# A change to a kernel

A Trainium2 kernel in raw Bass. Each change is traced through the code before it is run; then its result is given, and at the end why.

## The inputs

From the reference program:

~~~python
D_MODEL = 1024
BATCH = 1
SEQ = 256
DEPTH = 2
HEAD_DIM = 64
ROPE_THETA = 10000.0
EPS = 1e-6
Q_BLOCK = 128
A_HEADS = 4
MOBA_BLOCK = 256
MOBA_TOPK = 3
B_HEADS = 8
B_KV_HEADS = 2
WINDOW = 128
C_HEADS = 4
C_HALF = HEAD_DIM // 2
N_BRANCH = 3
D_FF = 2816
CONV_W = 3
A_W = A_HEADS * HEAD_DIM
B_QW = B_HEADS * HEAD_DIM
B_KVW = B_KV_HEADS * HEAD_DIM
C_W = C_HEADS * HEAD_DIM
IN_SIZES = (A_W, A_W, A_W, B_QW, B_KVW, B_KVW, C_W, C_W, C_W, N_BRANCH * D_MODEL)
IN_COLS = sum(IN_SIZES)
SPLIT_POINTS = tuple(np.cumsum(IN_SIZES)[:-1].tolist())
DEPTH_2 = 4
N_MIXERS = 3
RET_HEADS = 4
RET_DK = D_MODEL // RET_HEADS
RET_DV = 2 * RET_DK
RET_CHUNK = 128
GN_EPS = 1e-5
LRU_WIDTH = (5 * D_MODEL) // 4
LRU_BLOCKS = 10
LRU_BLOCK_DIM = LRU_WIDTH // LRU_BLOCKS
CONV_WIDTH = 4
LRU_C = 8.0
MLA_HEADS = 8
MLA_NOPE = 128
MLA_ROPE = 64
MLA_V = 128
MLA_Q_RANK = 384
MLA_KV_RANK = 256
ATTN_BLOCK = 128
D_FF_2 = 4 * D_MODEL
ROPE_BASE = 10000.0
LN_EPS = 1e-5
RMS_EPS = 1e-6
def setup_inputs(seed=0):
    out = dict(first_inputs(seed))
    for name, value in second_inputs(seed + 1).items():
        if name != "x":
            out[name + "_2"] = value
    return out
def setup_inputs(seed=0):
    import zlib
    import numpy as np
    out = dict(_drawn_inputs(seed))
    spreads = {}
    factors = {'qn_a': 8.0,
     'kn_a': 8.0,
     'qn_b': 8.0,
     'kn_b': 8.0,
     'sinks': 7.847,
     'qn_c': 4.759,
     'kn_c': 4.295,
     'subln': 4.365,
     'mlp_norm': 3.463,
     'conv_b': 5.791,
     'ret_gn_g_2': 8.0,
     'lru_conv_b_2': 8.0,
     'lru_b_a_2': 8.0,
     'lru_b_x_2': 8.0,
     'mla_q_norm_2': 8.0,
     'mla_kv_norm_2': 8.0,
     'mla_w_uq_2': 3.663}
    for name, (base, spread) in spreads.items():
        noise = np.random.default_rng([zlib.crc32(name.encode()), seed]).standard_normal(out[name].shape)
        drawn = base * np.exp(spread * noise) if base else spread * noise
        out[name] = __import__('jax').numpy.asarray(drawn.astype(out[name].dtype))
    for name, factor in factors.items():
        out[name] = (out[name] * factor).astype(out[name].dtype)
    return out
~~~

## The kernel

This version passes the check below. Parts that the changes do not touch are left out, as marked.

~~~python
from contextlib import ExitStack
import numpy as np
import concourse.bass as bass
from concourse import mybir
ALU = mybir.AluOpType
ACT = mybir.ActivationFunctionType
F32 = mybir.dt.float32
F32R = mybir.dt.float32r
I32 = mybir.dt.int32
AX = mybir.AxisListType.X
P = 128
S = 256
TT = S // P
D = 1024
# ... lines 15 to 17 left out
HD = 64
EPS = 1e-6
# ... lines 20 to 28 left out
FFT = FF // P
# ... lines 30 to 33 left out
MH, NOPE, ROPE, MV, QR, KVR = 8, 128, 64, 128, 384, 256
FF2 = 4096
NSLOT, SLOT = 5, 2048
AHEAD = 3
NBANK = 4
MAP = P + S
C_ID = 0
C_CAUSAL = C_ID + P
# ... lines 42 to 49 left out
PF_ATTN, PF_MLP, PF_CB, PF_CW = 0, 8, 16, 60
PF = 192
G_RET, G_LCW, G_LCB, G_BA, G_BX, G_LAM, G_QN, G_KN = 0, 32, 72, 82, 92, 102, 112, 115
G_ALL = 117
NORMS = 8
TAIL, HALVES = 3, 2
T_QA, T_KA, T_QB, T_KB, T_QC, T_KC, T_SUB = 0, 64, 128, 192, 256, 288, 320
# ... lines 57 to 61 left out
    causal = np.where(k <= q, 0.0, -1e30)
# ... lines 63 to 95 left out
        self.r, self.uses, self.fills, self.seq = r, uses, fills, seq
# ... lines 97 to 99 left out
        self.n, self.uses, self.fills = n, [0] * n, [0] * n
# ... lines 101 to 110 left out
def plan():
    slots, banks, tabs, his = Ring(NSLOT), Ring(NBANK), Ring(1), Ring(1)
    def rows(name, tt):
        for h in range(HALVES):
            banks.take(name, (tt, h))
            his.take(name, (tt, h))
    def bank(name, ns, hi=False):
        for n in ns:
            banks.take(name, n)
            if hi:
                his.take(name, n)
    def slot(name, ns, cols=SLOT, dmas=1):
        for n in ns:
            slots.take(name, n, weight=16 * dmas).cols = cols
    def head(name, weights, ns, out, keys, dmas=1):
        rows(name, 0)
        slot(weights, ns, dmas=dmas)
        bank(out, [keys[0]])
        rows(name, 1)
        bank(out, [keys[1]])
# ... lines 131 to 239 left out
    for c in range(6, 10):
        slot("lw", [c])
        bank("lw", [c])
    for g in range(2):
        his.take("lru", g)
    slot("lwo", range(5))
    layer_norm(2)
# ... lines 247 to 278 stand in the diff
    layer_norm(5)
    retention(1)
    layer_norm(6)
    mlp(3)
    layer_norm(7)
    return slots, banks, tabs, his
def build(nc, I, out):
    slots, banks, tabs, his = plan()
    with ExitStack() as ctx:
# ... lines 288 to 292 left out
        wlo = [sb(f"slot_lo_{r}", SLOT, dt=F32R) for r in range(NSLOT)]
        whi = [sb(f"slot_hi_{r}", SLOT, dt=F32R) for r in range(NSLOT)]
# ... lines 295 to 301 left out
        parg = sb("parg", G_ALL)
# ... lines 303 to 307 left out
        arena = sb("arena", 17408)
        zeros = sb("zeros", 512, dt=mybir.dt.bfloat16)
        bank = [ctx.enter_context(nc.psum_tensor(f"bank{r}", [P, 512], F32)) for r in range(NBANK)]
        acc = ctx.enter_context(nc.psum_tensor("acc", [P, TT, D], F32))
        def area(at, *shape):
            n = int(np.prod(shape))
            a = arena[:, at:at + n]
            if len(shape) == 2:
                return a.rearrange("p (a b) -> p a b", b=shape[1])
            if len(shape) == 3:
                return a.rearrange("p (a b c) -> p a b c", b=shape[1], c=shape[2])
            return a
        ident = con[:, C_ID:C_ID + P]
        causal = con[:, C_CAUSAL:C_CAUSAL + MAP]
        band = con[:, C_BAND:C_BAND + MAP]
        cosr, sinr, cos4, sin4 = (trig[:, i, :] for i in range(4))
# ... lines 324 to 346 left out
        rtm = area(4096, 4, 512)
        rv = area(6144, TT, 2048)
        rg = area(10240, 16, S)
        rsd = area(14336, RH, MAP)
        lu, lr, li, la, lth, lgt = (area(i * 2560, LT, S) for i in range(6))
        lwa = area(15360, LT, P)
        lwx = tab[:, 0:LW].rearrange("p (n e) -> p n e", e=P)
        mc = area(0, TT, 640)
        mcn = area(1280, TT, 640)
# ... lines 356 to 362 stand in the diff
        mkn = area(11008, 8, S)
        mv = area(13056, TT, D)
        mtm = area(3072, 4, 512)
        y2 = xn
        def parts(i, at, j, jat, *shape):
            n = int(np.prod(shape))
            return [spl[k][:, c:c + n].rearrange("p (a b) -> p a b", b=shape[-1]) if len(shape) == 2 else
                    spl[k][:, c:c + n].rearrange("p (a b c) -> p a b c", b=shape[1], c=shape[2])
                    for k, c in ((i, at), (j, jat))]
        hT = parts(0, 0, 0, 2048, DT, S)
        yT1 = parts(1, 0, 1, 2048, DT, S)
        mrgs = parts(0, 0, 0, 2048, DT, S)
# ... lines 375 to 381 stand in the diff
        slot_full = [sem(f"slot_full{r}") for r in range(NSLOT)]
        slot_hi = [sem(f"slot_hi{r}") for r in range(NSLOT)]
        slot_lo = [sem(f"slot_lo{r}") for r in range(NSLOT)]
        slot_free = [sem(f"slot_free{r}") for r in range(NSLOT)]
        bank_full = [sem(f"bank_full{r}") for r in range(NBANK)]
        bank_read = [sem(f"bank_read{r}") for r in range(NBANK)]
# ... lines 388 to 393 left out
        V = {n: sem(n) for n in names}
        block = ctx.enter_context(nc.Block())
        def full(eng, u):
            eng.wait_ge(bank_full[u.r], u.uses + 1)
# ... lines 398 to 404 left out
            def ahead(self, u):
                self.upto(u.seq + AHEAD)
        def evacuated(eng, u):
            eng.wait_ge(bank_read[u.r], u.uses + 2)
        @block.sync
        def _(sp):
            def load(u, *moves):
                sp.wait_ge(slot_free[u.r], u.uses + 1)
                for dst, src in moves:
                    sp.dma_start(dst, src).then_inc(slot_full[u.r], 16)
            def columns(w, c, n=256, k=8):
                def at(r):
                    return (raw[r][:, 0:k * n].rearrange("p (k n) -> p k n", n=n),
                            w[:, c:c + n].rearrange("(k p) n -> p k n", p=P))
                return at
            def half(w, c, i, n=512, to=0):
                def at(r):
                    return (raw[r][:, :].rearrange("p (k n) -> p k n", n=512)[:, :, to:to + n],
                            w[i * 512:(i + 1) * 512, c:c + n].rearrange("(k p) n -> p k n", p=P))
                return at
            def rows(w, c):
                def at(r):
                    return (raw[r][:, :].rearrange("p (k n) -> p k n", n=D),
                            w[c:c + 2 * P, :].rearrange("(k p) n -> p k n", p=P))
                return at
            def put(u, *what):
                load(u, *(w(u.r) for w in what))
# ... lines 432 to 436 left out
            for L in range(DEPTH):
                def of(name):
                    return I[name][L]
# ... lines 440 to 504 left out
            def retention(n):
# ... lines 506 to 515 left out
                sp.wait_ge(V["tab_free"], u.uses + 1)
                sp.dma_start(tab[:, 0:RH * MAP], I["decay"]).then_inc(V["tab_full"], 16)
# ... lines 518 to 527 left out
            for c in range(2, 5):
                put(slots["lw", c], columns(I["lru_w_in_2"][0], LW + c * 256))
                if c == 2:
                    sp.wait_ge(V["tab_free"], tabs["lg", 0].uses + 1)
# ... lines 532 to 534 left out
            for c in range(6, 10):
                put(slots["lw", c], columns(I["lru_w_in_2"][0], (c - 5) * 256))
            for c in range(5):
                if c == 1:
                    layer_norm(2)
                put(slots["lwo", c], rows(I["lru_w_o_2"][0], c * 256))
            mlp(1)
            def part(u, per, at, w, c, n):
                k = w.shape[0] // P
# ... lines 544 to 552 stand in the diff
                c0, c1 = (2 * i) * (NOPE + ROPE), (2 * i + 1) * (NOPE + ROPE)
                load(u, part(u, 384, 0, w, c0, NOPE), part(u, 384, NOPE, w, c1, NOPE),
                     part(u, 384, 2 * NOPE, w, c0 + NOPE, ROPE), part(u, 384, 2 * NOPE + ROPE, w, c1 + NOPE, ROPE))
            for g in range(2):
                put(slots["mukv", g], columns(I["mla_w_ukv_2"][0], g * D, D, 2))
            for c in range(4):
                put(slots["mwo", c], rows(I["mla_w_o_2"][0], c * 256))
# ... lines 560 to 562 left out
            for tt in range(TT):
                for h in range(HALVES):
                    sp.wait_ge(V["out_ready"], HALVES * tt + h + 1)
                    c = slice(h * 512, (h + 1) * 512)
                    sp.dma_start(out[0, tt * P:(tt + 1) * P, c], x[:, tt, c]).then_inc(V["stored"], 16)
            sp.wait_ge(V["stored"], TT * HALVES * 16)
        @block.tensor
        def _(pe):
            done = []
            def mm(o, w, m, start=True, stop=True, inc=None, transpose=False):
                if transpose:
                    i = nc.tensor.transpose(o, w, ident)
                else:
                    i = nc.tensor.matmul(o, w, m, start=start, stop=stop)
                if inc is not None:
                    i.then_inc(inc, 1)
                elif done:
                    i.then_inc(done.pop(0), 1)
            def product(o, ws, ms, start, stop, inc=None):
                for i, (a, b) in enumerate(((0, 0), (0, 1), (1, 0))):
                    mm(o, ws(a), ms(b), start and i == 0, stop and i == 2, inc if i == 2 else None)
            def freed(u):
                done.append(slot_free[u.r])
            def flush():
                while done:
                    pe.drain().then_inc(done.pop(0), 1)
            def wait(sem, value):
                flush()
                pe.wait_ge(sem, value)
            def arrived(u):
                pe.wait_ge(slot_lo[u.r], u.uses + 1)
# ... lines 594 to 597 left out
            def open_bank(u):
                pe.wait_ge(bank_read[u.r], u.uses + 1)
                return bank[u.r], bank_full[u.r]
            def token_rows(u, o, tt, end=None, fresh=()):
                w, n = wide(u.r), 256
                for k in range(DT):
                    if fresh and k % 4 == 0:
                        evacuated(pe, fresh[k // 4])
                    product(o[:, tt * n:(tt + 1) * n], lambda i: hT[i][:, k, tt * P:(tt + 1) * P],
                            lambda i: w[i][:, k, 0:n], k == 0, k == DT - 1, end if k == DT - 1 else None)
            def token_major(u, b):
                arrived(u)
                o, end = open_bank(b)
                for tt in range(TT):
                    token_rows(u, o, tt, end if tt == TT - 1 else None)
                freed(u)
# ... lines 614 to 618 left out
            def token_pair(us, bs):
                opened = [open_bank(b) for b in bs]
# ... lines 621 to 625 left out
            def rows_turned(name, src, tt, ready, count):
                flush()
                for h in range(HALVES):
                    pe.wait_ge(ready, count + HALVES * tt + h + 1)
# ... lines 630 to 634 left out
            def head(name, turned, us, bs):
                for tt in range(TT):
                    if tt:
                        turned(1)
                    o, end = open_bank(bs[tt])
                    for i, u in enumerate(us):
                        if tt == 0:
                            arrived(u)
# ... lines 643 to 662 stand in the diff
                for tt in range(TT):
                    evacuated(pe, banks[name, tt])
                    for j in range(2):
                        mm(o[:, j * S + tt * P:j * S + (tt + 1) * P], back[:, tt, i * S + j * P:i * S + (j + 1) * P], None,
                           inc=end if (j, tt) == (1, 1) else None, transpose=True)
            def feature_major(o, end, w, h):
                for j in range(2):
                    for k in range(DT):
                        product(o[:, j * S:(j + 1) * S], lambda i: w[i][:, k, j * P:(j + 1) * P],
# ... lines 672 to 677 left out
            def transposes(b, src, f, nf=2):
                o, end = open_bank(b)
                for j in range(nf):
                    for tt in range(TT):
                        mm(o[:, j * S + tt * P:j * S + (tt + 1) * P], src[:, tt, (f + j) * P:(f + j + 1) * P], None,
                           inc=end if (j, tt) == (nf - 1, TT - 1) else None, transpose=True)
# ... lines 684 to 695 left out
            def tail(us, lhs, ready, turned):
                for tt in range(TT):
                    for i, u in enumerate(us):
                        last = i == TAIL - 1
# ... lines 700 to 706 left out
            def project(name, n, lhs, ready, turned):
                def of(c):
                    return lambda i: lhs[i][:, 2 * c:2 * c + 2, :]
                for c in range(n - TAIL):
                    ready(c)
                    accumulate(slots[name, c], of(c), c == 0)
                flush()
                tail([slots[name, c] for c in range(n - TAIL, n)], [of(c) for c in range(n - TAIL, n)],
                     lambda i: ready(n - TAIL + i), turned)
# ... lines 716 to 728 left out
            def in_sbuf(name, keys=range(4)):
                flush()
                for u in {banks[name, k].r: banks[name, k] for k in keys}.values():
                    evacuated(pe, u)
# ... lines 733 to 756 left out
            def ln_turned(n):
                return lambda tt: rows_turned(f"ln{n}", x, tt, V["ln_scaled"], 4 * n)
# ... lines 759 to 887 left out
            def retention(n):
# ... lines 889 to 891 left out
                if n == 0:
                    wait(V["grows_loaded"], 8 * 16)
# ... lines 894 to 899 left out
                wait(V["rot_out"], (8, 19)[n])
# ... lines 901 to 919 left out
                project(k + "wo", 8, ryT, lambda c: pe.wait_ge(V["ry_ready"], 8 * n + c + 1), ln_turned(6 if n else 0))
# ... lines 921 to 929 left out
            for f in range(LT):
                in_sbuf("lw", [f // 2])
                o, end = open_bank(banks["lg", f])
                mm(o[:, 0:S], lwa[:, f, :], lu[:, f, :])
                mm(o[:, S:2 * S], lwx[:, f, :], lu[:, f, :], inc=end)
            done.append(V["tab_free"])
            for c in range(6, 10):
# ... lines 937 to 1010 stand in the diff
            flush()
        def col(a, n=1):
            return stat[:, a:a + n]
        def spread(a, *shape):
            n = len(shape)
            if n == 2:
                return a.rearrange("p (a o) -> p a o", o=1).to_broadcast([P, *shape])
            return a.rearrange("p (a b o) -> p a b o", a=shape[0], o=1).to_broadcast([P, *shape])
# ... lines 1019 to 1023 left out
        BN, MV, LVAR, LSTD, LR = 444, 480, 488, 490, 492
        C_SSQ, C_VAR, C_STD, C_R = 496, 500, 504, 508
        PROD, JUNK, LSUM, LNEG, LSSQ = 512, 576, 820, 822, 824
        LEPS = 826
        SM = 580
        def sm(g, k, tt=None, j=None):
            a = SM + (g * 6 + k) * 8
            if tt is None:
                return col(a, 8)
            return col(a + tt * 4 + j) if j is not None else col(a + tt * 4, 4)
# ... lines 1034 to 1047 left out
        def turned_heads(tts, c, nh, n, cc, ss, tm):
            v, o0, o1 = head_rows(qk, c, nh, n), head_rows(tm[0], 0, nh, n), head_rows(tm[1], 0, nh, n)
            def table(a, b, e):
                return con[:, a:a + TT * n].rearrange("p (t o n) -> p t o n", o=1, n=n)[:, :, :, b:e]\
                    .to_broadcast([P, TT, nh, e - b])
# ... lines 1053 to 1065 left out
        def _(act):
            A = nc.scalar.activation
            def copy(o, i, u, func=ACT.Copy, **kw):
                return A(o, i, func, **kw).then_inc(bank_read[u.r], 1)
# ... lines 1070 to 1122 left out
            def hi_part(name, k, o):
                u = banks[name, k]
                full(act, u)
                k = k if isinstance(k, int) else k[1]
                A(o[0][:, 2 * k:2 * k + 2, :], bank[u.r][:, :].rearrange("p (a s) -> p a s", s=S), ACT.Copy)\
                    .then_inc(V["hi_out"], 1)
# ... lines 1129 to 1168 left out
                def turned(js, g):
                    for i, j in enumerate(js):
                        u = banks[f"pt{L}", j]
                        full(act, u)
                        copy(pt1[:, g % 2, i, :], bank[u.r][:, 0:MAP], u)
# ... lines 1174 to 1235 left out
            def copies(name, k, dst, func=ACT.Copy):
                u = banks[name, k]
                full(act, u)
                copy(dst, bank[u.r][:, :].rearrange("p (a s) -> p a s", s=dst.shape[-1]), u, func=func)
# ... lines 1240 to 1265 left out
            def project(name, n):
                for c in range(n - 1):
                    weights.ahead(slots[name, c])
# ... lines 1269 to 1308 left out
            for i, c in enumerate(LRU_ORDER):
# ... lines 1310 to 1312 left out
                for j in range(2):
                    f = 2 * c + j
                    i = A(lu[:, f, :], bank[u.r][:, j * S:(j + 1) * S], ACT.Identity,
                          scale=parg[:, G_LCW + 30 + f:G_LCW + 31 + f], bias=parg[:, G_LCB + f:G_LCB + f + 1])
# ... lines 1317 to 1325 left out
            for g in range(2):
                fs = slice(5 * g, 5 * g + 5)
# ... lines 1328 to 1330 left out
                act.drain()
                A(lr[:, fs, :], la[:, fs, :], ACT.Square).then_inc(V["lru_exp"], 1)
                weights.ahead(slots["lw", 7 + g])
            for g in range(2):
                fs = slice(5 * g, 5 * g + 5)
                act.wait_ge(V["lru_ratio"], g + 1)
                A(lth[:, fs, :], lth[:, fs, :], ACT.Sqrt).then_inc(V["lru_root"], 1)
# ... lines 1338 to 1340 left out
            for g in range(2):
                fs = slice(5 * g, 5 * g + 5)
                act.wait_ge(V["lru_product"], g + 1)
                A(lyT[0][:, fs, :], lr[:, fs, :], ACT.Copy).then_inc(V["hi_out"], 1)
            project("lwo", 5)
            layer_norm(2)
            weights.ahead(slots["lwo", 4])
# ... lines 1348 to 1388 stand in the diff
            layer_norm(5)
            weights.ahead(slots["w2_2", 16])
            retention(1)
            layer_norm(6)
            weights.ahead(slots["r1wo", 7])
# ... lines 1394 to 1396 left out
        def _(dve):
            T, TS, TTO = nc.vector.tensor_copy, nc.vector.tensor_scalar, nc.vector.tensor_tensor
            STT, RED = nc.vector.scalar_tensor_tensor, nc.vector.tensor_reduce
            def d():
                dve.drain()
            def split(u):
                dve.wait_ge(slot_hi[u.r], u.uses + 1)
# ... lines 1404 to 1406 left out
            def lo_part(name, k, o):
                u = banks[name, k]
                dve.wait_ge(V["hi_out"], his[name, k].uses + 1)
                k = k if isinstance(k, int) else k[1]
                TTO(o[1][:, 2 * k:2 * k + 2, :], bank[u.r][:, :].rearrange("p (a s) -> p a s", s=S),
                    f32(o[0][:, 2 * k:2 * k + 2, :]), ALU.subtract).then_inc(bank_read[u.r], 1)
            nc.vector.memset(col(LEPS), LN_EPS)
            nc.vector.memset(zeros[:, :], 0.0).then_inc(V["zeroed"], 1)
            def params_out():
                u = banks["par", 0]
                full(dve, u)
                for i in range(DEPTH):
# ... lines 1419 to 1421 left out
                    last = T(par[:, i, 188:192], o[:, 60:64])
                last.then_inc(bank_read[u.r], 1)
            def lo_rows(name, tt):
                for h in range(HALVES):
                    u = banks[name, (tt, h)]
                    dve.wait_ge(V["hi_out"], his[name, (tt, h)].uses + 1)
                    o = [part[:, 4 * h:4 * h + 4, tt * P:(tt + 1) * P] for part in hT]
                    TTO(o[1], bank[u.r][:, :].rearrange("p (a s) -> p a s", s=P), f32(o[0]), ALU.subtract)\
                        .then_inc(bank_read[u.r], 1)
            def rstd(ssq, var, std, r, n, denom, eps, ready, rooted, count):
                TS(col(var, n), col(ssq, n), 1.0 / denom, eps, ALU.mult, ALU.add).then_inc(V[ready], 1)
# ... lines 1433 to 1435 left out
            def rms_norm(name, n):
                half = n % 2 * D
# ... lines 1438 to 1718 left out
            def copies(name, k, dst):
                u = banks[name, k]
                full(dve, u)
                T(dst, bank[u.r][:, :].rearrange("p (a s) -> p a s", s=dst.shape[-1])).then_inc(bank_read[u.r], 1)
# ... lines 1723 to 1755 left out
            def project(name, n):
                for c in range(n - 1):
                    weights.ahead(slots[name, c])
            def softplus():
                TS(col(SPZ, LT), parg[:, G_LAM:G_LAM + LT], -1.0, None, ALU.mult)
                d()
                TTO(col(SPA, LT), parg[:, G_LAM:G_LAM + LT], col(SPZ, LT), ALU.max).then_inc(V["softplus_in"], 1)
# ... lines 1763 to 1785 left out
            def rotated(u, c, s, first, n):
                full(dve, u)
                if n - first >= 2:
                    dve.wait_ge(V["rot_out"], n - 1)
                tm = rtm
                i = bank[u.r][:, :].rearrange("p (a s) -> p a s", s=S)
                for k, table in enumerate((c, s)):
# ... lines 1793 to 1812 stand in the diff
                    weights.ahead(slots[k + "w", c])
                if n == 0:
                    u = banks["par", 1]
                    full(dve, u)
                    T(parg[:, :], bank[u.r][:, 0:G_ALL]).then_inc(bank_read[u.r], 1)
# ... lines 1818 to 1827 left out
                for h in range(RH):
                    b = banks[k + "s", h]
                    full(dve, b)
                    TTO(rsd[:, h, :], bank[b.r][:, 0:MAP], tab[:, h * MAP:(h + 1) * MAP], ALU.mult)\
                        .then_inc(bank_read[b.r], 1)
                dve.drain().then_inc(V["tab_free"], 1)
                for h in range(RH):
# ... lines 1835 to 1848 left out
                    for tt, u in enumerate(us):
                        TS(ro[:, tt, h * RDV:(h + 1) * RDV], bank[u.r][:, :], col(MV + 2 * tt), col(LR + tt),
                           ALU.subtract, ALU.mult).then_inc(bank_read[u.r], 1)
                    weights.ahead(slots[k + "w", 17 + 2 * h])
                def lo(i):
                    dve.wait_ge(V["hi_out"], his[k + "t", i].uses + 1)
# ... lines 1855 to 1858 left out
                for i in range(8):
                    u = banks[k + "t", i]
                    full(dve, u)
                    for j in range(2):
                        f = 2 * i + j
                        last = STT(out=rg[:, f, :], in0=bank[u.r][:, j * S:(j + 1) * S],
# ... lines 1865 to 1885 left out
            for i, c in enumerate(LRU_ORDER):
# ... lines 1887 to 1889 left out
                for sh in (1, 2, 3):
                    for j in range(2):
                        f = 2 * c + j
                        tap = G_LCW + 10 * (3 - sh) + f
                        last = STT(out=lu[:, f, sh:S], in0=bank[u.r][:, j * S:(j + 1) * S - sh],
# ... lines 1895 to 1897 left out
                last.then_inc(bank_read[u.r], 1)
            weights.ahead(slots["lw", 5])
            for g in range(2):
                fs = slice(5 * g, 5 * g + 5)
# ... lines 1902 to 1904 left out
                TTO(lr[:, fs, :], lr[:, fs, :], spread(col(SP + 5 * g, 5), 5, S), ALU.mult).then_inc(V["lru_nl"], 1)
            weights.ahead(slots["lw", 6])
            for g in range(2):
                fs = slice(5 * g, 5 * g + 5)
# ... lines 1909 to 1912 left out
            for g in range(2):
                fs = slice(5 * g, 5 * g + 5)
# ... lines 1915 to 1924 left out
            for g in range(2):
                fs = slice(5 * g, 5 * g + 5)
                TTO(lr[:, fs, :], lr[:, fs, :], lgt[:, fs, :], ALU.mult).then_inc(V["lru_product"], 1)
            for g in range(2):
                fs = slice(5 * g, 5 * g + 5)
                dve.wait_ge(V["hi_out"], his["lru", g].uses + 1)
                TTO(lyT[1][:, fs, :], lr[:, fs, :], f32(lyT[0][:, fs, :]), ALU.subtract).then_inc(V["lru_y"], 1)
                if g == 0:
                    weights.ahead(slots["lw", 9])
            project("lwo", 5)
            layer_norm(2)
            weights.ahead(slots["lwo", 4])
# ... lines 1937 to 2005 stand in the diff
            layer_norm(5)
            weights.ahead(slots["w2_2", 16])
            retention(1)
            layer_norm(6)
            weights.ahead(slots["r1wo", 7])
# ... lines 2011 to 2013 left out
        def _(pool):
            TTO, T, TS = nc.gpsimd.tensor_tensor, nc.gpsimd.tensor_copy, nc.gpsimd.tensor_scalar
            for L in range(DEPTH):
# ... lines 2017 to 2019 left out
                pool.drain()
                gained_heads(TTO, QC1, 32, ((T_QC, 8), (T_KC, 8)))
                pool.drain()
                turned_heads(TTO, QC1, 16, 32, C_CC32, C_SS32, tmc)
                pool.drain()
# ... lines 2025 to 2036 left out
            def rotate(u, n, tm, out1, out2):
# ... lines 2038 to 2040 left out
                TTO(out2, c[:, S:2 * S], s[:, 0:S], ALU.add).then_inc(V["rot_out"], 1)
# ... lines 2042 to 2046 left out
            for g in range(2):
                fs = slice(5 * g, 5 * g + 5)
# ... lines 2049 to 2068 left out
~~~

## The check

Each version is built for the chip and then run in the instruction-level simulator with its race detector on. The run must end, and the outputs must be finite and agree with the reference within bounds. A version can fail by a data race, a semaphore race, a deadlock, NaN or inf, wrong values, a read of memory that it has not written, or a refusal by the build. The simulator fills memory that was never written with NaN and refuses most reads of bytes that still belong to an earlier tile.

## Change 1, to the kernel above

~~~diff
--- before.py
+++ after.py
@@ -247,32 +247,32 @@
     mlp(1)
     layer_norm(3)
     rows("ln3", 0)
+    slot("mw", [0, 1])
+    bank("mw", [0])
+    rows("ln3", 1)
+    bank("mw", [1])
     slot("mw", [2], dmas=2)
-    slot("mw", [0])
-    bank("mw", [2, 0])
-    rows("ln3", 1)
+    bank("mw", [2])
+    bank("mc", [0, 1])
     bank("mk", [0])
-    slot("mw", [1])
-    bank("mw", [1])
-    bank("mc", range(3))
-    for f in range(3):
+    for f in range(5):
         his.take("mc", f)
     for i in range(4):
         slot("muq", [i], 3 * 2 * (NOPE + ROPE), dmas=4)
-        bank("mq", [i])
-        if i % 2 == 0:
-            bank("mq", [4 + i // 2])
-    slot("mukv", [0])
-    bank("mkv", [0, 1, 4, 6])
-    slot("mukv", [1])
-    bank("mkv", [2, 3, 5, 7])
-    bank("ms", range(4))
-    bank("ms", range(4, 8))
+        bank("mq", ([0, 4], [1], [2, 5], [3])[i])
+        if i == 0:
+            bank("mc", [2])
+    slot("mukv", range(2))
+    bank("mkv", range(4))
+    bank("ms", range(8))
+    bank("mkv", [4, 6])
     bank("mp", range(4))
     bank("my", range(2))
+    bank("mkv", [5, 7])
     bank("mp", range(4, 8))
+    bank("mt", range(2), True)
     bank("my", range(2, 4))
-    bank("mt", range(4), True)
+    bank("mt", range(2, 4), True)
     slot("mwo", range(4))
     layer_norm(4)
     mlp(2)
@@ -356,7 +356,6 @@
         sc2 = area(0, 2, 4, MAP)
         pt2 = area(3072, 2, 4, MAP)
         mcsq = area(15104, TT, 640)
-        mcg = area(6144, 5, S)
         mkp = area(7424, S)
         mqr = area(7936, 4, S)
         mqn = area(8960, 8, S)
@@ -375,7 +374,7 @@
         hid = parts(1, 0, 1, 1536, 3, 2, S)
         ryT = parts(0, 0, 1, 0, 16, S)
         lyT = parts(0, 0, 1, 0, LT, S)
-        mcT = parts(0, 0, 0, 2048, 5, S)
+        mcT = parts(1, 0, 1, 2048, 5, S)
         yT2 = parts(1, 0, 1, 2048, DT, S)
         def f32(a):
             return a.bitcast(F32)
@@ -544,9 +543,9 @@
                 return (raw[u.r][:, 0:k * per].rearrange("p (k n) -> p k n", n=per)[:, :, at:at + n],
                         w[:, c:c + n].rearrange("(k p) n -> p k n", p=P))
             u, w = slots["mw", 2], I["mla_w_in_2"][0]
+            for i in range(2):
+                put(slots["mw", i], half(w, 0, i))
             load(u, part(u, 256, 0, w, QR + 128, 192), part(u, 256, 192, w, QR + KVR, ROPE))
-            for c in range(2):
-                put(slots["mw", c], columns(w, c * 256))
             layer_norm(4)
             for i in range(4):
                 u, w = slots["muq", i], I["mla_w_uq_2"][0]
@@ -643,20 +642,6 @@
                         evacuated(pe, banks[name, (tt, i)])
                         half_rows(u, o, tt, i, end)
                         if tt:
-                            freed(u)
-            def head_by_chunks(name, turned, pairs, held=()):
-                opened = {}
-                for tt in range(TT):
-                    if tt:
-                        turned(1)
-                    for i, (u, b) in enumerate(pairs):
-                        if tt == 0:
-                            arrived(u)
-                            opened[i] = open_bank(b)
-                        o, end = opened[i]
-                        token_rows(u, o, tt, end if tt else None,
-                                   [banks[name, (tt, h)] for h in range(HALVES)] if i == 0 else ())
-                        if tt and u not in held:
                             freed(u)
             def turned_back(name, i, b):
                 o, end = open_bank(b)
@@ -937,74 +922,115 @@
                 two_tiles(slots["lw", c], banks["lw", c])
             project("lwo", 5, lyT, lambda c: pe.wait_ge(V["lru_y"], 1 if c < 2 else 2), ln_turned(2))
             mlp(1, ln_turned(3))
+            head("ln3", ln_turned(3), [slots["mw", i] for i in range(2)], [banks["mw", tt] for tt in range(TT)])
             u = slots["mw", 2]
-            head_by_chunks("ln3", ln_turned(3), [(slots["mw", c], banks["mw", c]) for c in (2, 0)], held=(u,))
+            arrived(u)
+            o, end = open_bank(banks["mw", 2])
+            for tt in range(TT):
+                token_rows(u, o, tt, end if tt else None)
+            def latents(fs, b):
+                o, end = open_bank(banks["mc", b])
+                for i, f in enumerate(fs):
+                    for tt in range(TT):
+                        mm(o[:, i * S + tt * P:i * S + (tt + 1) * P], mcn[:, tt, f * P:(f + 1) * P], None,
+                           inc=end if (f, tt) == (fs[-1], 1) else None, transpose=True)
+            wait(V["cn_ready"], 1)
+            latents((0, 1), 0)
+            latents((2,), 1)
             o, end = open_bank(banks["mk", 0])
             w = wide(u.r)
             for k in range(DT):
                 product(o[:, 0:S], lambda i: w[i][:, k, P:2 * P],
                         lambda i: hT[i][:, k, :], k == 0, k == DT - 1, end if k == DT - 1 else None)
             freed(u)
-            token_major(slots["mw", 1], banks["mw", 1])
-            wait(V["cn_ready"], 1)
-            for i in range(3):
-                transposes(banks["mc", i], mcn, 2 * i, 2 if i < 2 else 1)
             wait(V["mcT_ready"], 3)
             for i in range(4):
                 u = slots["muq", i]
                 arrived(u)
                 w = [part[u.r][:, 0:3 * 384].rearrange("p (k n) -> p k n", n=384) for part in (whi, wlo)]
-                o, end = open_bank(banks["mq", i])
-                for j in range(2):
+                def straight():
+                    o, end = open_bank(banks["mq", i])
+                    for j in range(2):
+                        for k in range(3):
+                            product(o[:, j * S:(j + 1) * S], lambda a: w[a][:, k, j * P:(j + 1) * P],
+                                    lambda a: mcT[a][:, k, :], k == 0, k == 2, end if (j, k) == (1, 2) else None)
+                def turning(o, end):
                     for k in range(3):
-                        product(o[:, j * S:(j + 1) * S], lambda a: w[a][:, k, j * P:(j + 1) * P],
-                                lambda a: mcT[a][:, k, :], k == 0, k == 2, end if (j, k) == (1, 2) else None)
+                        product(o[:, (i % 2) * S:(i % 2 + 1) * S],
+                                lambda a: w[a][:, k, 2 * NOPE:3 * NOPE],
+                                lambda a: mcT[a][:, k, :], k == 0, k == 2, end if (i % 2, k) == (1, 2) else None)
                 if i % 2 == 0:
-                    turned, turned_end = open_bank(banks["mq", 4 + i // 2])
-                for k in range(3):
-                    product(turned[:, (i % 2) * S:(i % 2 + 1) * S],
-                            lambda a: w[a][:, k, 2 * NOPE:3 * NOPE],
-                            lambda a: mcT[a][:, k, :], k == 0, k == 2, turned_end if (i % 2, k) == (1, 2) else None)
+                    straight()
+                    both = open_bank(banks["mq", 4 + i // 2])
+                    turning(*both)
+                else:
+                    turning(*both)
+                    straight()
                 freed(u)
+                if i == 0:
+                    wait(V["cn_ready"], 2)
+                    latents((3, 4), 2)
+            wait(V["mcT_ready"], 5)
+            def kv(g):
+                u = slots["mukv", g]
+                return u, [part[u.r][:, :].rearrange("p (k h n) -> p k h n", h=4, n=256) for part in (whi, wlo)]
             for g in range(2):
-                u = slots["mukv", g]
+                u, w = kv(g)
                 arrived(u)
-                w = [part[u.r][:, :].rearrange("p (k h n) -> p k h n", h=4, n=256) for part in (whi, wlo)]
                 for i in range(2):
                     o, end = open_bank(banks["mkv", 2 * g + i])
                     for j in range(2):
                         for k in range(2):
                             product(o[:, j * S:(j + 1) * S], lambda a: w[a][:, k, 2 * i + j, 0:P],
                                     lambda a: mcT[a][:, 3 + k, :], k == 0, k == 1, end if (j, k) == (1, 1) else None)
+            def mla_pairs(h):
+                p = 64 * (h % 2)
+                return [(mqn[:, h, :], mkn[:, h, :]), (mqr[p:p + 64, h // 2, :], mkp[p:p + 64, :])]
+            def mla_values(g):
+                u, w = kv(g)
                 for tt in range(TT):
                     o, end = open_bank(banks["mkv", 4 + 2 * tt + g])
                     for k in range(2):
                         product(o[:, :], lambda a: mcT[a][:, 3 + k, tt * P:(tt + 1) * P],
                                 lambda a: w[a][:, k, :, P:2 * P], k == 0, k == 1, end if k == 1 else None)
                 freed(u)
-            def mla_pairs(h):
-                p = 64 * (h % 2)
-                return [(mqn[:, h, :], mkn[:, h, :]), (mqr[p:p + 64, h // 2, :], mkp[p:p + 64, :])]
-            wait(V["rot_out"], 11)
-            in_sbuf("mq", range(4))
-            in_sbuf("mkv", range(8))
-            softmax_scores("ms", range(8), mla_pairs)
-            for g in range(2):
+            def mla_transposes(g):
                 wait(V["mla_probs"], g + 1)
                 for j in range(4):
                     prob_transposes("mp", banks["mp", 4 * g + j], sc2[:, g, j, :])
-                in_sbuf("mp", range(4 * g, 4 * g + 4))
-                for tt in range(TT):
-                    o, end = open_bank(banks["my", 2 * g + tt])
-                    for j in range(4):
-                        h = 4 * g + j
+            def mla_weighted(g):
+                opened = [open_bank(banks["my", 2 * g + tt]) for tt in range(TT)]
+                in_sbuf("mkv", [4 + g, 6 + g])
+                for j in range(4):
+                    h = 4 * g + j
+                    in_sbuf("mp", [h])
+                    for tt in range(TT):
+                        o, end = opened[tt]
                         weighted(o[:, j * P:(j + 1) * P], pt2[:, g, j, :],
                                  lambda k, h=h: mv[:, k, h * P:(h + 1) * P], tt, end if j == 3 else None)
-            in_sbuf("my")
-            for i in range(4):
-                transposes(banks["mt", i], y2, 2 * i)
-            in_sbuf("mt")
-            project("mwo", 4, yT2, lambda c: None, ln_turned(4))
+            def mla_turned(g):
+                in_sbuf("my", [2 * g, 2 * g + 1])
+                for i in (2 * g, 2 * g + 1):
+                    transposes(banks["mt", i], y2, 2 * i)
+            def mla_ready(c):
+                if c == 1:
+                    mla_turned(1)
+                in_sbuf("mt", [c])
+            wait(V["rot_out"], 10)
+            in_sbuf("mq", range(4))
+            in_sbuf("mkv", range(2))
+            softmax_scores("ms", range(4), mla_pairs)
+            wait(V["rot_out"], 11)
+            in_sbuf("mkv", range(2, 4))
+            softmax_scores("ms", range(4, 8), mla_pairs)
+            mla_values(0)
+            mla_transposes(0)
+            mla_weighted(0)
+            mla_values(1)
+            mla_transposes(1)
+            mla_turned(0)
+            mla_weighted(1)
+            project("mwo", 4, yT2, mla_ready, ln_turned(4))
             mlp(2, ln_turned(5))
             retention(1)
             mlp(3, lambda tt: None)
@@ -1348,41 +1374,70 @@
             mlp(1)
             layer_norm(3)
             weights.ahead(slots["w2_1", 16])
-            weights.ahead(slots["mw", 2])
+            weights.ahead(slots["mw", 0])
+            for tt in range(TT):
+                u = banks["mw", tt]
+                full(act, u)
+                copy(mc[:, tt, 0:512], bank[u.r][:, :], u)
+                evacuated(act, u)
+                last = A(mcsq[:, tt, 0:QR], mc[:, tt, 0:QR], ACT.Square, accum_out=col(C_SSQ + tt))
+            last.then_inc(V["ckv_squared"], 1)
+            act.wait_ge(V["ckv_var"], 1)
+            A(col(C_STD, 2), col(C_VAR, 2), ACT.Sqrt).then_inc(V["ckv_std"], 1)
+            weights.ahead(slots["mw", 1])
+            def latents(fs):
+                for f in fs:
+                    u = banks["mc", (0, 0, 1, 2, 2)[f]]
+                    full(act, u)
+                    j = (0, 1, 0, 0, 1)[f]
+                    A(mcT[0][:, f, :], bank[u.r][:, j * S:(j + 1) * S], ACT.Copy, scale=parg[:, G_QN + f:G_QN + f + 1])\
+                        .then_inc(V["hi_out"], 1)
+            latents(range(3))
             u = banks["mw", 2]
             full(act, u)
             copy(mc[:, :, 512:640], bank[u.r][:, :].rearrange("p (t n) -> p t n", t=TT)[:, :, 0:P], u)
-            for c in range(2):
-                weights.ahead(slots["mw", c])
-                copies("mw", c, mc[:, :, c * 256:(c + 1) * 256])
-            for c in range(3):
-                evacuated(act, banks["mw", c])
-            for i, (c0, n) in enumerate(((0, QR), (QR, KVR))):
-                for tt in range(TT):
-                    last = A(mcsq[:, tt, c0:c0 + n], mc[:, tt, c0:c0 + n], ACT.Square, accum_out=col(C_SSQ + 2 * i + tt))
+            evacuated(act, u)
+            for tt in range(TT):
+                last = A(mcsq[:, tt, QR:QR + KVR], mc[:, tt, QR:QR + KVR], ACT.Square, accum_out=col(C_SSQ + 2 + tt))
             last.then_inc(V["ckv_squared"], 1)
-            act.wait_ge(V["ckv_var"], 1)
-            A(col(C_STD, 4), col(C_VAR, 4), ACT.Sqrt).then_inc(V["ckv_std"], 1)
-            for f in range(3):
-                n = 2 if f < 2 else 1
-                evacuated(act, banks["mc", f])
-                A(mcT[0][:, 2 * f:2 * f + n, :], mcg[:, 2 * f:2 * f + n, :], ACT.Copy).then_inc(V["hi_out"], 1)
+            act.wait_ge(V["ckv_var"], 2)
+            A(col(C_STD + 2, 2), col(C_VAR + 2, 2), ACT.Sqrt).then_inc(V["ckv_std"], 1)
+            u = banks["mk", 0]
+            full(act, u)
+            copy(mkp[:, :], bank[u.r][:, 0:S], u)
+            weights.ahead(slots["mw", 2])
             for i in range(4):
-                weights.ahead(slots["muq", i])
+                if i % 2:
+                    copies("mq", 4 + i // 2, mqr[:, i - 1:i + 1, :])
                 copies("mq", i, mqn[:, 2 * i:2 * i + 2, :])
-            for g in range(2):
-                weights.ahead(slots["mukv", g])
-                for i in (2 * g, 2 * g + 1):
-                    copies("mkv", i, mkn[:, 2 * i:2 * i + 2, :])
-            for g in range(2):
+                if i == 0:
+                    latents((3, 4))
+                if i < 3:
+                    weights.ahead(slots["muq", i])
+            for i in range(4):
+                copies("mkv", i, mkn[:, 2 * i:2 * i + 2, :])
+            weights.ahead(slots["muq", 3])
+            def mla_exps(g):
                 exps("mla_max", "mla_probs", g, g + 1, (NOPE + ROPE) ** -0.5, sc2)
+            def values_out(g):
+                copies("mkv", 4 + g, mv[:, 0:1, g * 512:(g + 1) * 512])
+            mla_exps(0)
+            weights.ahead(slots["mukv", 0])
+            values_out(0)
+            mla_exps(1)
+            values_out(1)
             for j in range(4):
                 u = banks["mp", 4 + j]
                 full(act, u)
                 copy(pt2[:, 1, j, :], bank[u.r][:, 0:MAP], u)
-            for i in range(4):
+            for i in range(2):
                 hi_part("mt", i, yT2)
-            project("mwo", 4)
+            weights.ahead(slots["mukv", 1])
+            weights.ahead(slots["mwo", 0])
+            for i in range(2, 4):
+                hi_part("mt", i, yT2)
+            for c in range(1, 3):
+                weights.ahead(slots["mwo", c])
             layer_norm(4)
             weights.ahead(slots["mwo", 3])
             mlp(2)
@@ -1793,20 +1848,18 @@
                     last = TTO(tm[:, 2 * (n % 2) + k, :].rearrange("p (a s) -> p a s", s=S), i,
                                table.rearrange("p (o s) -> p o s", o=1).to_broadcast([P, 2, S]), ALU.mult)
                 last.then_inc(bank_read[u.r], 1)
-            def exchanged(u, i, out, n):
-                full(dve, u)
-                w = out.shape[-1] * (out.shape[1] if len(out.shape) == 3 else 1)
+            def exchanged(a, i):
+                w = a.shape[1] * S
                 def of(a, rows=slice(0, P)):
                     return a[rows, 0:w].rearrange("p (a s) -> p a s", s=S)
-                def table(a, rows=slice(0, P)):
-                    return a[rows, :].rearrange("p (o s) -> p o s", o=1).to_broadcast([a[rows, :].shape[0], w // S, S])
+                def table(t, rows=slice(0, P)):
+                    return t[rows, :].rearrange("p (o s) -> p o s", o=1).to_broadcast([t[rows, :].shape[0], w // S, S])
                 for b in range(4):
                     r, to = slice(32 * b, 32 * b + 32), slice(32 * (b ^ 1), 32 * (b ^ 1) + 32)
-                    TTO(of(mtm[:, 2 * i + 1, :], to), of(bank[u.r], r), table(sin4, r), ALU.mult)
-                TTO(of(mtm[:, 2 * i, :]), of(bank[u.r]), table(cos4), ALU.mult).then_inc(bank_read[u.r], 1)
-                d()
-                TTO(out if len(out.shape) == 3 else out.rearrange("p (a s) -> p a s", s=S), of(mtm[:, 2 * i, :]),
-                    of(mtm[:, 2 * i + 1, :]), ALU.add).then_inc(V["rot_out"], 1)
+                    TTO(of(mtm[:, 2 * i + 1, :], to), a[r, :, :], table(sin4, r), ALU.mult)
+                TTO(of(mtm[:, 2 * i, :]), a, table(cos4), ALU.mult)
+                d()
+                TTO(a, of(mtm[:, 2 * i, :]), of(mtm[:, 2 * i + 1, :]), ALU.add).then_inc(V["rot_out"], 1)
             def retention(n):
                 k, n0 = f"r{n}", (0, 11)[n]
                 for c in (8, 9):
@@ -1937,69 +1990,79 @@
             mlp(1)
             layer_norm(3)
             weights.ahead(slots["w2_1", 16])
-            weights.ahead(slots["mw", 2])
             weights.ahead(slots["mw", 0])
-            exchanged(banks["mk", 0], 0, mkp, 8)
-            weights.ahead(slots["mw", 1])
-            dve.wait_ge(V["ckv_squared"], 1)
-            TS(col(C_VAR, 2), col(C_SSQ, 2), 1.0 / QR, EPS, ALU.mult, ALU.add)
-            TS(col(C_VAR + 2, 2), col(C_SSQ + 2, 2), 1.0 / KVR, EPS, ALU.mult, ALU.add).then_inc(V["ckv_var"], 1)
-            dve.wait_ge(V["ckv_std"], 1)
-            nc.vector.reciprocal(col(C_R, 4), col(C_STD, 4))
-            d()
-            for i, (c0, n) in enumerate(((0, QR), (QR, KVR))):
+            def normed(i, c0, n):
+                dve.wait_ge(V["ckv_squared"], i + 1)
+                TS(col(C_VAR + 2 * i, 2), col(C_SSQ + 2 * i, 2), 1.0 / n, EPS, ALU.mult, ALU.add).then_inc(V["ckv_var"], 1)
+                dve.wait_ge(V["ckv_std"], i + 1)
+                nc.vector.reciprocal(col(C_R + 2 * i, 2), col(C_STD + 2 * i, 2))
+                d()
                 for tt in range(TT):
                     last = TS(mcn[:, tt, c0:c0 + n], mc[:, tt, c0:c0 + n], col(C_R + 2 * i + tt), None, ALU.mult)
-            last.then_inc(V["cn_ready"], 1)
-            for i in range(3):
-                u = banks["mc", i]
+                last.then_inc(V["cn_ready"], 1)
+            def latents(fs):
+                for f in fs:
+                    u, j = banks["mc", (0, 0, 1, 2, 2)[f]], (0, 1, 0, 0, 1)[f]
+                    dve.wait_ge(V["hi_out"], his["mc", (1, 1, 2, 4, 4)[f]].uses + 1)
+                    last = STT(out=mcT[1][:, f, :], in0=bank[u.r][:, j * S:(j + 1) * S],
+                               scalar=parg[:, G_QN + f:G_QN + f + 1], in1=f32(mcT[0][:, f, :]), op0=ALU.mult,
+                               op1=ALU.subtract).then_inc(V["mcT_ready"], 1)
+                    if f in (1, 2, 4):
+                        dve.drain().then_inc(bank_read[u.r], 1)
+            normed(0, 0, QR)
+            weights.ahead(slots["mw", 1])
+            latents(range(3))
+            normed(1, QR, KVR)
+            weights.ahead(slots["mw", 2])
+            latents((3, 4))
+            weights.ahead(slots["muq", 0])
+            evacuated(dve, banks["mk", 0])
+            exchanged(mkp.rearrange("p (a s) -> p a s", s=S), 0)
+            weights.ahead(slots["muq", 1])
+            evacuated(dve, banks["mq", 4])
+            exchanged(mqr[:, 0:2, :], 0)
+            weights.ahead(slots["muq", 2])
+            evacuated(dve, banks["mq", 5])
+            exchanged(mqr[:, 2:4, :], 1)
+            def mla_max(g):
+                masked_max("ms", range(4 * g, 4 * g + 4), sc2, g, causal, (NOPE + ROPE) ** -0.5, "mla_max")
+            def values_out(g):
+                u = banks["mkv", 6 + g]
                 full(dve, u)
-                for j in range(2 if i < 2 else 1):
-                    f = 2 * i + j
-                    last = TS(mcg[:, f, :], bank[u.r][:, j * S:(j + 1) * S], parg[:, G_QN + f:G_QN + f + 1], None,
-                              ALU.mult)
-                last.then_inc(bank_read[u.r], 1)
-            for f in range(3):
-                n = 2 if f < 2 else 1
-                dve.wait_ge(V["hi_out"], his["mc", f].uses + 1)
-                TTO(mcT[1][:, 2 * f:2 * f + n, :], mcg[:, 2 * f:2 * f + n, :], f32(mcT[0][:, 2 * f:2 * f + n, :]),
-                    ALU.subtract).then_inc(V["mcT_ready"], 1)
-            for i in range(4):
-                weights.ahead(slots["muq", i])
-                if i % 2:
-                    exchanged(banks["mq", 4 + i // 2], i // 2, mqr[:, i - 1:i + 1, :], 9 + i // 2)
-            def values_out(i):
-                tt, g = i // 2, i % 2
-                u = banks["mkv", 4 + i]
-                full(dve, u)
-                T(mv[:, tt, g * 512:(g + 1) * 512], bank[u.r][:, :]).then_inc(bank_read[u.r], 1)
-            weights.ahead(slots["mukv", 0])
-            values_out(0)
-            values_out(2)
-            weights.ahead(slots["mukv", 1])
-            values_out(1)
-            values_out(3)
-            for g in range(2):
-                masked_max("ms", range(4 * g, 4 * g + 4), sc2, g, causal, (NOPE + ROPE) ** -0.5, "mla_max")
-            for g in range(2):
-                dve.wait_ge(V["mla_probs"], g + 1)
-                nc.vector.reciprocal(sm(g, 4), sm(g, 2))
-                d()
-                if g == 0:
-                    for j in range(4):
-                        u = banks["mp", j]
-                        full(dve, u)
-                        T(pt2[:, 0, j, :], bank[u.r][:, 0:MAP]).then_inc(bank_read[u.r], 1)
-                    d()
+                T(mv[:, 1, g * 512:(g + 1) * 512], bank[u.r][:, :]).then_inc(bank_read[u.r], 1)
+            def mla_out(g):
                 for tt in range(TT):
                     u = banks["my", 2 * g + tt]
                     full(dve, u)
                     TTO(y2[:, tt, g * 512:(g + 1) * 512].rearrange("p (h n) -> p h n", n=P),
                         bank[u.r][:, :].rearrange("p (h n) -> p h n", n=P), spread(sm(g, 4, tt), 4, P), ALU.mult)\
                         .then_inc(bank_read[u.r], 1)
-            for i in range(4):
+            def mla_divisors(g):
+                dve.wait_ge(V["mla_probs"], g + 1)
+                nc.vector.reciprocal(sm(g, 4), sm(g, 2))
+                d()
+            mla_max(0)
+            weights.ahead(slots["muq", 3])
+            mla_max(1)
+            values_out(0)
+            mla_divisors(0)
+            for j in range(4):
+                u = banks["mp", j]
+                full(dve, u)
+                T(pt2[:, 0, j, :], bank[u.r][:, 0:MAP]).then_inc(bank_read[u.r], 1)
+            mla_out(0)
+            weights.ahead(slots["mukv", 0])
+            values_out(1)
+            mla_divisors(1)
+            for i in range(2):
                 lo_part("mt", i, yT2)
-            project("mwo", 4)
+            mla_out(1)
+            weights.ahead(slots["mukv", 1])
+            weights.ahead(slots["mwo", 0])
+            for i in range(2, 4):
+                lo_part("mt", i, yT2)
+            for c in range(1, 3):
+                weights.ahead(slots["mwo", c])
             layer_norm(4)
             weights.ahead(slots["mwo", 3])
             mlp(2)
~~~

### Trace

1. Hunks in order.
- Plan: `mw` becomes halves 0, 1 plus slot 2. New bank order: mw0, mw1, mw2, mc0, mc1, mk0, mq0, mq4, mc2, mq1, mq2, mq5, mq3, mkv0-3, ms0-7, mkv4, mkv6, mp0-3, my0-1, mkv5, mkv7, mp4-7, mt0-1, my2-3, mt2-3. `his` takes five `mc`.
- Areas: `mcg` goes; `mcT` moves from `spl[0]` to `spl[1]`.
- SP: `mw` 0 and 1 load by `half`, then slot 2.
- PE: `head_by_chunks` goes; latents, queries, keys, values, scores and output are reordered.
- ACT: copies, squares, `mcT[0]`, rope copies, half of the values.
- DVE: `exchanged` works in place in SBUF; norms in two parts; `mcT[1]` by STT; the tail is reordered.

2. Bank order on PE. `head` opens mw0 after rows 0 and mw1 after `turned(1)`, as the plan takes them. Then come mw2, `latents((0, 1), 0)`, `latents((2,), 1)`, mk0. Trip i=0 gives mq0, mq4, then `latents((3, 4), 2)`; i=1 uses the held mq4 and then opens mq1; i=2 gives mq2, mq5; i=3 gives mq3. Values 4+2*tt+g give 4, 6 and later 5, 7. `mla_turned(0)` precedes `my` 2, 3, and `mla_turned(1)` follows. Every take matches.

3. One `bank_read` per use? mw0-2, mk0, mq0-5, mkv0-3: ACT copy. mc0-2: DVE drain at f = 1, 2, 4 only. mkv4, 5: ACT `4 + g`; mkv6, 7: DVE `6 + g`. mp0-3 DVE, mp4-7 ACT, my DVE, mt `lo_part`. Each use has exactly one.

4. Can the four-bank ring lock? Number a0=0, a1=1, mw0=2, a2=3, a3=4, mw1=5, mw2=6, mc0=7, mc1=8, mk0=9, mq0=10, mq4=11, mc2=12, mq1=13. Opening mq0 needs mw2 read: ACT reads it after `latents(range(3))`, which needs only mc0 and mc1 full. mq4 needs mc0, released by DVE. mq1 needs mk0, which ACT copies after `ckv_var` 2; DVE reaches that in `normed(1)` without needing mq1. mq5 (15) needs mq4, copied at ACT i=1, after PE i=1 closes it. mq3 (16) needs mc2, released by DVE latents (3, 4). No cycle here.

5. Tail of the ring: mkv4=29, mkv6=30, mp0-3=31-34, my0=35, my1=36, mkv5=37, mkv7=38, mp4-7=39-42, mt0=43, mt1=44, my2=45, my3=46. mp2 needs mkv4, which ACT reads after `mla_exps(0)`. my0 needs mp0, copied by DVE after `mla_divisors(0)`. mkv5 needs mp2. mp4 needs my0, read in `mla_out(0)`; mp6 needs mkv5, read by ACT after `mla_exps(1)`. mt0 needs mp4, copied by ACT; my2 needs mp6. DVE does `lo_part` 0, 1 before `mla_out(1)`, and PE issues mt0, 1 before my2, 3. Consistent.

6. Weight slots, five of them, `AHEAD` 3. With mw0=s: muq0=s+3, muq1=s+4, mukv0=s+7, mwo0=s+9, mwo3=s+12. `ahead(mw0)` reaches muq0; `ahead(mw1)` reaches muq1. muq2 reuses mw0, freed in `head`. mukv1 (s+8) reuses muq0, flushed by `wait(V["cn_ready"], 2)`. DVE calls `ahead` on muq0, muq1, muq2 before `mla_max(0)`, so both `arrived(mukv)` are met. mwo3 reuses mukv0, freed in `mla_values(0)`; it is reached by `ahead(mwo0)`, after PE has passed that point. s+13 reuses mukv1, asked only after mt2, 3. No lock.

7. Does the early `mcT` in `spl[1]` collide? It covers columns 0-1279 and 2048-3327, no longer over `hT`, which the mk product still reads while latents are written. `yT2` covers the same columns: mt0, 1 write 0-1023, over f=3 (768-1023), which `mla_values(1)` reads. PE issues `mla_values(1)` before mt0, and ACT waits on mt0's `bank_full`. The Trainium skill's TensorE page states that matmuls start and complete in program order. The overwrite is ordered; `hid` was consumed before ln3.

8. `mcT` values and ordering. ACT writes psum*gain to `mcT[0]`; DVE forms psum*gain minus that. DVE waits `his["mc", (1, 1, 2, 4, 4)[f]]`, so for the two-feature banks both ACT reads finish before DVE reads: no bank conflict. `mcT_ready` is 3, then 5; PE waits 3 for muq (k=0-2) and 5 for keys (3, 4). The `scale` is a per-partition operand, which the Trainium skill's ScalarE page says ACTIVATE takes.

9. Latent columns. Two halves of 512 rows times columns 0-511 give `mc[..., 0:512]`; mw2 holds 512-703 plus a second rope copy, 192+64=256 columns, full. Copy 0:128 fills 512-639. The first squares read 0-383 after `evacuated(act, u)`; the second read 384-639 after mw2's. `C_SSQ`, `C_VAR`, `C_STD` and `C_R` use pairs 0-1 and 2-3; `normed(i)` waits i+1 on both semaphores.

10. `exchanged` in place. The inputs `a[r, :, :]` and `sin4` rows r start in the same quadrant, so the VectorE two-input hazard does not arise. The product goes to rows b^1 of `mtm`; `d()` separates all reads and products from the overwrite of `a`. Who wrote `a`? ACT copies mk0, mq4, mq5; DVE waits `evacuated` on each. `mtm` 3072-5119 overlaps `pt2`, whose ACT half begins at 4608, but that copy follows PE's `rot_out` 11.

11. `rot_out`: 8 from retention 0, then mk 9, mq4 10, mq5 11. PE waits 10 for heads 0-3, which use `mqr` 0, 1 and `mkp`; 11 for heads 4-7. Keys: mkv 0-1, then 2-3. Retention 1 still sees 19.

12. Values and probabilities. `mla_weighted` waits mkv 4+g and 6+g, and each mp h; `mv[:, 0:1, ...]` gives the copy shape [P, 1, 512]. `sc2` 0-3071 overlies `mc` and `mcn`, whose last reads precede the scores. Nothing is left unwritten.

13. `mla_ready(1)` issues transposes, not merely a wait. Does `tail` call `ready` once per i? Lines 700 to 706 are left out. A second call would repeat the transposes; the printed lines do not show one.

14. Forecast: no printed fault stands. The riskiest new access is `yT2` over `mcT`, closed by mt0's `bank_full` after `mla_values(1)`. The residual risk is the unseen `tail` call. A pass is expected.

Verdict before the run: it passes the check (chance of passing: 82 in 100).

### Result

The version failed with a data race.

~~~text
RaceCondition: Single-core race (core 0)
WRITE(arena) without proper synchronization with prior op READ(arena) which is DVE instruction #1113, but this WRITE is only synchronized with DVE instructions through #1112.
Prior Instruction I-19567 : DVE TensorTensor out=[dt.float32@arena_set+7424:[[17408, 128], [1, 256]]] in=[dt.float32@arena_set+3072:[[17408, 128], [1, 256]], dt.float32@arena_set+3584:[[17408, 128], [1, 256]]] op=AluOpType.add  update:S[rot_out]++1
Current Instruction I-19571 : DVE TensorTensor wait:S[bank_read1]>=93 out=[dt.float32@arena_set+560640:[[17408, 32], [1, 512]]] in=[dt.float32@arena_set+7936:[[17408, 32], [1, 512]], dt.float32@trig_set+768:[[1024, 32], [0, 2], [1, 256]]] op=AluOpType.mult 
~~~

## Trying a fix

The message sets a DVE write of the arena against a DVE read known only through #1112, one short of #1113. The read is the closing add of `exchanged(mkp..., 0)`: its inputs 3072 and 3584 are `mtm[:, 0, :]` and `mtm[:, 1, :]`, its output 7424 is `mkp`. The write reads `mqr` at 7936 and lands at 560640 = 32 * 17408 + 3584, `mtm[:, 1, :]` from partition 32: the first product of `exchanged(mqr[:, 0:2, :], 0)`. The inner `d()` comes before the add, and the `evacuated` wait concerns ACT's copy. The change put both calls on pair 0; formerly the norm's `d()` stood between. Neighbouring calls need different pairs, a drain or a wait that covers the read. Alternating 0, 1, 0 suffices: the middle call's `d()` orders the reuse, and `mq5` cannot meet `mq4` on pair 1.

~~~diff
--- before.py
+++ after.py
@@ -2021,8 +2021,8 @@
             weights.ahead(slots["muq", 1])
             evacuated(dve, banks["mq", 4])
-            exchanged(mqr[:, 0:2, :], 0)
+            exchanged(mqr[:, 0:2, :], 1)
             weights.ahead(slots["muq", 2])
             evacuated(dve, banks["mq", 5])
-            exchanged(mqr[:, 2:4, :], 1)
+            exchanged(mqr[:, 2:4, :], 0)
             def mla_max(g):
                 masked_max("ms", range(4 * g, 4 * g + 4), sc2, g, causal, (NOPE + ROPE) ** -0.5, "mla_max")
~~~

The `mq4` call now writes 4096-5119, which the `mk` add does not read; the `mq5` call returns to 3072-4095 after the `d()` inside the `mq4` call. ACT's `pt2` half from 4608 still follows `rot_out` 11, whose add comes after a drain behind the `mq4` add. No count or space changes. The remaining risk is a later fault hidden so far, chiefly repeated `ready` calls in the left-out part of `tail`. A pass is likely. Chance of passing: 77 in 100.

The patched version passed the check.

The pass confirms that alternating the pairs cures the fault. No drain is added and no part of the change is given up, though the patched version was not run on a chip. The cause's "The change put both calls on pair 0" is false: the kernel above already passed 0 for `mk` and `i // 2`, also 0, for `mq4`. The change made them neighbours. The two edits were not tested separately.

## Why change 1 failed

A `d()` orders only what comes before it, and the wait on ACT's copy adds nothing here, because that copy does not follow DVE's own last read. The check's message gives the rule: the later write must be synchronized with that read, by a drain or by a wait that covers it.

Harm on a chip is not shown by these runs. The Trainium skill's VectorE page measures stale same-engine reads after writes; here a write follows a read.

The trace in hindsight. Step 10 went wrong. It says "`d()` separates all reads and products from the overwrite of `a`", which holds inside one call. It then checked `mtm` against `pt2`, and never against the next call's `mtm`. Running the three calls by hand with i = 0, 0, 1 would have shown it: no `d()` follows the last printed line of `exchanged`, and the next call opens by writing `mtm[:, 2 * i + 1, :]` at the same i. Between the two calls stands `weights.ahead(slots["muq", 1])`, whose lines are left out in part; that it gives no order is known from the message, which counts only through #1112.

The warning was not the index alone but the order of calls: the diff removes `nc.vector.reciprocal(col(C_R, 4), col(C_STD, 4))` and its `d()` from between them, and puts the `mk` call behind both norms.

Step 13's doubt about `mla_ready` is no fault that the check finds: the patched version keeps that function and passes. Step 14's "no printed fault stands" was false, and it named `yT2` over `mcT` as the riskiest new access, while the race was on `mtm`.

To carry over. When a change moves calls of a VectorE helper next to each other, list the scratch columns by call index and, where two calls share columns, check for a drain, or a wait that covers the read, between one call's last read and the next call's first write. Look also for a drain or a wait that the moved-away code used to supply.
